# A change to a kernel

A Trainium2 kernel in Tile. Each change is traced through the code before it is run; then its result is given, and at the end why.

## The inputs

From the reference program:

~~~python
D_MODEL = 1024
BATCH = 1
SEQ = 512
DEPTH = 2
S5_WIDTH = D_MODEL // 2
S5_GROUP = 16
S5_GROUPS = S5_WIDTH // S5_GROUP
S5_STATE = 64
DT_MIN = 1e-3
DT_MAX = 1e-1
SB_WIDTH = D_MODEL - S5_WIDTH
SB_HEAD_DIM = 64
SB_HEADS = SB_WIDTH // SB_HEAD_DIM
SB_BLOCK = 128
EVEN_IN = S5_WIDTH + 3 * SB_WIDTH
CONV_WIDTH = D_MODEL
CONV_SIZE = 31
FFN_HIDDEN = 4 * D_MODEL
N_EVEN = (DEPTH + 1) // 2
N_ODD = DEPTH // 2
DEEPNORM_ALPHA = (2 * DEPTH) ** 0.25
DEEPNORM_BETA = (8 * DEPTH) ** -0.25
LN_EPS = 1e-5
kernel_name = "s5_stickbreak_conformer_deepnorm_hybrid"
~~~

The reference program's inputs, by name, type and shape:

~~~text
x: float32 [1, 512, 1024]
ln1_g: float32 [2, 1024]
ln1_b: float32 [2, 1024]
ln2_g: float32 [2, 1024]
ln2_b: float32 [2, 1024]
ffn_w1: float32 [2, 1024, 4096]
ffn_b1: float32 [2, 4096]
ffn_w2: float32 [2, 4096, 1024]
ffn_b2: float32 [2, 1024]
mix_w_in: float32 [1, 1024, 2048]
mix_b_in: float32 [1, 2048]
s5_lambda_re: float32 [1, 32, 64]
s5_lambda_im: float32 [1, 32, 64]
s5_log_dt: float32 [1, 32]
s5_b_re: float32 [1, 32, 64, 16]
s5_b_im: float32 [1, 32, 64, 16]
s5_c_re: float32 [1, 32, 16, 64]
s5_c_im: float32 [1, 32, 16, 64]
s5_d: float32 [1, 512]
s5_w_glu: float32 [1, 512, 1024]
s5_b_glu: float32 [1, 1024]
mix_w_out: float32 [1, 1024, 1024]
mix_b_out: float32 [1, 1024]
conv_w_pw1: float32 [1, 1024, 2048]
conv_b_pw1: float32 [1, 2048]
conv_w_dw: float32 [1, 31, 1024]
conv_b_dw: float32 [1, 1024]
conv_ln_g: float32 [1, 1024]
conv_ln_b: float32 [1, 1024]
conv_w_pw2: float32 [1, 1024, 1024]
conv_b_pw2: float32 [1, 1024]
~~~

## The kernel

This version passes the check below. Parts that the changes do not touch are left out, as marked.

~~~python
import math
from contextlib import ExitStack
import concourse.bass as bass
import concourse.tile as tile
from concourse import mybir
from concourse.masks import make_identity
from concourse._compat import with_exitstack
F32 = mybir.dt.float32
F32R = mybir.dt.float32r
I32 = mybir.dt.int32
AF = mybir.ActivationFunctionType
ALU = mybir.AluOpType
PSUM = bass.MemoryType.PSUM
P = 128
T = 512
H = 256
D = 1024
KT = D // P
ALPHA = 4.0 ** 0.25
EPS = 1e-5
MAGIC = 12582912.0
LOG2E = 1.4426950408889634
LN2HI = 0.693359375
LN2LO = -2.12194440e-4
INV2PI = 0.15915494309189535
C1 = 6.28125
C2 = 0.0019350051879882812
C3 = 3.0199159819e-07
TWOPI = 6.2831850
GELU_C = 0.7978845608028654
GELU_A = 0.044715
CONV = 31
PE_TAPS = ((2, 6, 8, 9, 11, 14, 13, 14), (10, 10, 10, 10, 10, 10, 13, 8))
TAIL = "P60 P70 V60 V70 G61 G71 N0 P71 P61 V61 V71 N1".split()
DBUFS = 6
SPLIT_TILES = 2
FFN_BLOCKS = ((8, 8, 8, 8), (8, 8, 6, 4, 6))
LEAD = 6
TOGETHER = {'fl1': 2}
LN_ON_V = "abcd"
KEEP_FROM = 8
AHEAD = (5, 4)
FJ = 3
BEFORE = (1, 3, 1, 2)
ATT = "sC0 sA0 sB0 sB1 wC0 wB0 sC1 wB1 vB sA1 wA0 wC1 vC wA1 vA"
MIX_BUFS = (3, 4, 1, 4, 3)
WARM = 24
QK_BUFS = (1, 1)
TABLES_FIRST = (0, 1, 2, 3)
ORDER = "q0 s0 y0 s1 y1 a0 rows q1 s2 y2 a1 s3 y3 q2 gelu a2 q3 glu a3".split()
class Weights:
    def __init__(self, tc, ahead):
        self.tc, self.nc, self.ahead = tc, tc.nc, ahead
        self.slots, self.units, self.raw, self.urgent, self.fence, self.hold = [], [], None, True, None, False
        self.done, self.got, self.chunk, self.ready, self.kept = 0, 0, {}, {}, {}
    def add_slots(self, pool, n):
        self.slots += [(pool, len(self.slots) + i) for i in range(n)]
    def fetch(self, i):
        key, src, nk, ncol, off, width = self.units[i]
        if key not in self.chunk:
            self.chunk[key] = self.raw.tile([P, nk, width], F32, tag="raw", name=f"raw{i}", bufs=2)
            self.nc.sync.dma_start(self.chunk[key], src)
    def prep_to(self, n):
        if self.urgent:
            with self.tc.high_priority():
                self._prep(n)
        else:
            self._prep(n)
    def _prep(self, n):
        nc = self.nc
        while self.done < min(n, len(self.units)):
            key, src, nk, ncol, off, width = self.units[self.done]
            if key[0] == "split":
                pool, s = self.slots[self.done % len(self.slots)]
                w = tuple(pool.tile([P, nk, ncol], F32R, tag=f"w{x}{s}", name=f"w{x}{self.done}", bufs=1) for x in ("hi", "lo"))
                for x, d in zip(w, self.kept[key[1]]):
                    nc.gpsimd.dma_start(x, d)
                self.ready[self.done] = w
                self.done += 1
                continue
            self.fetch(self.done)
            raw = self.chunk[key][:, :, off : off + ncol]
            pool, s = self.slots[self.done % len(self.slots)]
            hi = pool.tile([P, nk, ncol], F32R, tag=f"whi{s}", name=f"whi{self.done}", bufs=1)
            lo = pool.tile([P, nk, ncol], F32R, tag=f"wlo{s}", name=f"wlo{self.done}", bufs=1)
            if key[0] == "q":
                i0 = nc.scalar.mul(hi, raw, 0.125).ins
                i1 = nc.vector.scalar_tensor_tensor(lo, raw, 0.125, hi.bitcast(F32), op0=ALU.mult, op1=ALU.subtract).ins
            else:
                i0 = nc.scalar.copy(hi, raw).ins
                i1 = nc.vector.tensor_sub(lo, raw, hi.bitcast(F32)).ins
            if self.fence:
                self.tc.add_manual_dep(i0, self.fence[0], NOSYNC, reason="behind the layer norm")
                self.tc.add_manual_dep(i1, self.fence[1], NOSYNC, reason="behind the layer norm")
            self.ready[self.done] = (hi, lo)
            self.done += 1
    def keep(self, i):
        w = self.next()
        self.kept[i] = tuple(self.tc.dram_tile([P, *w[0].shape[1:]], F32, name=f"kept{x}{i}") for x in "hl")
        for x, d in zip(w, self.kept[i]):
            self.nc.sync.dma_start(d, x.bitcast(F32))
    def first(self):
        self._prep(1)
        self.got += 1
        return self.ready.pop(0)
    def next(self):
        self.prep_to(self.got + 1 + (0 if self.hold else self.ahead))
        r = self.ready.pop(self.got)
        self.got += 1
        return r
def units_of(name, w, k0, nk, cols, width):
    ncol = 1024 // nk
    out = []
    for c in cols:
        base = c // width * width
        src = w[k0 * P : (k0 + nk) * P, base : base + width].rearrange("(k p) n -> p k n", p=P)
        out.append(((name, k0, base), src, nk, ncol, c - base, width))
    return out
SET = {AF.Sin: "trig_and_small", AF.Exp: "natural_log_exp_and_others", AF.Ln: "natural_log_exp_and_others",
       AF.Tanh: "sigmoid_and_others", AF.Sigmoid: "sigmoid_and_others", AF.Silu: "silu_and_others",
       AF.Abs_reciprocal_sqrt: "abs_reciprocal_sqrt_and_small"}
NOSYNC = mybir.DependencyInfo(mybir.DependencyClass.NoSync, mybir.DependencyReason.DATA)
class Act:
    def __init__(self, tc):
        self.tc, self.nc, self.cur, self.load, self.run = tc, tc.nc, None, None, []
    def __call__(self, out, in_, func, **kw):
        want = SET.get(func)
        if want is None:
            return self.nc.scalar.activation(out, in_, func, **kw).ins
        if want != self.cur:
            load = self.nc.scalar.preload_act_table_set(want).ins
            for name in self.run:
                self.tc.add_manual_dep(load, name, NOSYNC, reason="table set")
            self.cur, self.load, self.run = want, load, []
        ins = self.nc.scalar.activation(out, in_, func, **kw).ins
        self.tc.add_manual_dep(ins, self.load.name, NOSYNC, reason="table set")
        self.run.append(ins.name)
@with_exitstack
def kernel_body(ctx: ExitStack, tc: tile.TileContext, a: dict, out: bass.AP):
    nc = tc.nc
    act = Act(tc)
    V, S, G, PE = nc.vector, nc.scalar, nc.gpsimd, nc.tensor
    cst = ctx.enter_context(tc.tile_pool(name="cst", bufs=1))
    pgp = ctx.enter_context(tc.tile_pool(name="pgp", bufs=1))
    def const(shape, name, dt=F32):
        return cst.tile(shape, dt, tag=name, name=name)
    def page(name, dt=F32R):
        return pgp.tile([P, T], dt, tag="pg", name=name, bufs=24)
    X = [const([P, T], f"X{j}") for j in range(KT)]
# ... lines 150 to 170 left out
    PV = const([P, nrow], "PV")
    bq8 = const([P, 4], "bq8")
    PB = const([P, 16], "PB")
    def pv(n, i):
        if n == "mix_b_in":
            return PB[:, i : i + 1]
        return PV[:, vrow[n] + i : vrow[n] + i + 1]
    def split(hi, lo, src):
        i0 = S.copy(hi, src).ins
        i1 = V.tensor_sub(lo, src, hi.bitcast(F32)).ins
        return i0.name, i1.name
    def gemm(ps, w, ksl, xs, c0, c1, start=True, stop=True):
        hi, lo = w
        n = len(xs)
        for k in range(n):
            xh, xl = xs[k]
            for i, (u, v) in enumerate(((hi, xh), (hi, xl), (lo, xh))):
                ins = PE.matmul(ps[:, c0:c1], u[:, k, ksl], v[:, c0:c1], start=start and k == 0 and i == 0,
                                stop=stop and k == n - 1 and i == 2).ins
        return ins
    wpool = ctx.enter_context(tc.tile_pool(name="mw", bufs=1))
    mix = ExitStack()
    mps = mix.enter_context(tc.tile_pool(name="mps", bufs=2, space=PSUM))
    att = mix.enter_context(tc.tile_pool(name="att", bufs=2))
    s5 = mix.enter_context(tc.tile_pool(name="s5", bufs=1))
    w_in, w_glu, w_out = a["mix_w_in"][0], a["s5_w_glu"][0], a["mix_w_out"][0]
    units = units_of("u", w_in, 0, 8, range(0, 512, 128), 128)
    for o in ORDER:
        if o[0] == "q":
            for s in range(1, 4):
                units += units_of("-qkv"[s], w_in, 0, 8, [512 * s + 128 * int(o[1])], 128)
        elif o == "glu":
            for j in range(2):
                units += units_of("glu", w_glu, 0, 4, [256 * j], 256)
                units += units_of("glu", w_glu, 0, 4, [512 + 256 * j], 256)
    units += units_of("mo", w_out, 0, 4, range(0, D, 256), 256)
    def psum(tag, name, bufs):
        return mps.tile([P, T], F32, tag=tag, name=name, bufs=bufs)
    def mm(name):
        return psum("mm", name, MIX_BUFS[0])
    def zz(name):
        return psum("z", name, MIX_BUFS[1])
    def s5ps(name):
        return psum("z", name, MIX_BUFS[1])
    nat = s5.tile([96, P], F32, tag="nat", name="nat")
    V.memset(nat, 0.0)
    brow = s5.tile([16, P], F32, tag="brow", name="brow")
    S.dma_start(nat[0:16, :], a["s5_lambda_re"][0].rearrange("(r g) n -> r (g n)", g=2))
    S.dma_start(nat[16:32, :], a["s5_lambda_im"][0].rearrange("(r g) n -> r (g n)", g=2))
    nsm = s5.tile([96, 34], F32, tag="nsm", name="nsm")
    S.dma_start(nsm[32:48, 0:2], a["s5_log_dt"][0].rearrange("(r g) -> r g", g=2))
    S.dma_start(nsm[64:80, 0:32], a["s5_d"][0].rearrange("(r f) -> r f", f=32))
    S.dma_start(brow, a["mix_b_in"].rearrange("a (r f) -> (a r) f", f=P))
    V.tensor_copy(nat[32:48].rearrange("r (g n) -> r g n", g=2), nsm[32:48, 0:2].unsqueeze(2).broadcast_to([16, 2, 64]))
    V.tensor_copy(nat[64:80].rearrange("r (t f) -> r t f", t=4), nsm[64:80, 0:32].unsqueeze(1).broadcast_to([16, 4, 32]))
    W = Weights(tc, 2)
    W.add_slots(wpool, 3)
    W.raw, W.units = s5, units
    with tc.high_priority():
        W.fetch(0)
    xin = []
    with tc.high_priority():
        for j in range(KT):
            tag, bufs = (("spt", MIX_BUFS[3]), ("wt", MIX_BUFS[4]), ("qh", 1))[(0, 1, 0, 1, 0, 1, 0, 2)[j]]
            xt = att.tile([P, 4, P], F32, tag=tag, name=f"xin{j}", bufs=bufs)
            nc.sync.dma_start(xt, a["x"][0][:, P * j : P * (j + 1)].rearrange("(b p) f -> p b f", p=P))
            xin.append(xt)
    W.fetch(1)
    Braw = s5.tile([P, 2, 16, 16], F32, tag="Braw", name="Braw")
    Craw = [s5.tile([P, 4, P], F32, tag="sp", name=f"Craw{i}", bufs=6) for i in range(2)]
    for i, n in enumerate(("re", "im")):
        nc.sync.dma_start(Braw[:, i], a[f"s5_b_{n}"][0].rearrange("(r g) n q -> (g n) r q", g=2))
        csrc = a[f"s5_c_{n}"][0].rearrange("(i g) p n -> (g p) i n", i=4)
        for h in range(2):
            nc.sync.dma_start(Craw[i][:, :, h * 64 : (h + 1) * 64], csrc)
    warm = psum("av", "warm", MIX_BUFS[2])
    for i in range(WARM):
        ready = PE.transpose(warm[:, :P], ident, ident).ins
    xs, w0, u0 = [], None, mm("u0")
    def u0_part(k, after):
        xh, xl = xs[k]
        for i, (u, v) in enumerate(((w0[0], xh), (w0[0], xl), (w0[1], xh))):
            ins = PE.matmul(u0, u[:, k], v, start=k == 0 and i == 0, stop=k == KT - 1 and i == 2).ins
            tc.add_manual_dep(ins, after, NOSYNC, reason="order of the first products")
            after = ins.name
        return ins
    u0_last = ready
    for j in range(KT):
        ps = (mm if j % 2 else s5ps)(f"xT{j}")
        for b in range(4):
            ins = PE.transpose(ps[:, b * P : (b + 1) * P], xin[j][:, b, :], ident).ins
            if j == 0 or j > 2:
                tc.add_manual_dep(ins, u0_last.name, NOSYNC, reason="order of the first products")
        xh, xl = page(f"x0h{j}"), page(f"x0l{j}")
        with tc.high_priority():
            W.fence = split(xh, xl, ps)
            if j == 0:
                W.fence = None
                w0 = W.first()
        S.copy(X[j], ps)
        xs.append((xh, xl))
        if j > 1:
            u0_last = u0_part(j - 2, ins.name)
        if j == 2:
            parp = zz("parp")
            ins = PE.transpose(parp[:, :96], nat, ident[:96, :96]).ins
            tc.add_manual_dep(ins, u0_last.name, NOSYNC, reason="order of the first products")
            PE.transpose(parp[:, 96:112], brow, ident[:16, :16])
            par = s5.tile([P, 96], F32, tag="par", name="par")
            V.tensor_copy(par, parp[:, :96])
            V.tensor_copy(PB, parp[:, 96:112])
            V.tensor_scalar(bq8, PB[:, 4:8], 0.125, None, op0=ALU.mult)
    for k in (KT - 2, KT - 1):
        u0_last = u0_part(k, u0_last.name)
    W.prep_to(3)
    W.fence = None
    LR, LI, LDT, DD = par[:, 0:16], par[:, 16:32], par[:, 32:48], par[:, 64:80]
    cnt = [0]
    def small(w=16, dt=F32):
        cnt[0] += 1
        return s5.tile([P, w], dt, tag=f"sm{cnt[0]}", name=f"sm{cnt[0]}")
    def ts(o, x, s1, s2, op0, op1):
        V.tensor_scalar(o, x, s1, s2, op0=op0, op1=op1)
        return o
    def tt(o, x, y, op):
        V.tensor_tensor(o, x, y, op=op)
        return o
    def stt(o, x, s, y, op0, op1):
        V.scalar_tensor_tensor(o, x, s, y, op0=op0, op1=op1)
        return o
    def exps(x):
        xc = ts(small(), x, -87.0, 88.0, ALU.max, ALU.min)
        k = ts(small(), xc, LOG2E, MAGIC, ALU.mult, ALU.add)
        ts(k, k, MAGIC, None, ALU.subtract, ALU.bypass)
        r = stt(small(), k, -LN2HI, xc, ALU.mult, ALU.add)
        stt(r, k, -LN2LO, r, ALU.mult, ALU.add)
        s = ts(small(), r, 1.0 / math.factorial(8), None, ALU.mult, ALU.bypass)
        for n in range(7, 0, -1):
            stt(s, s, 1.0 / math.factorial(n), r, ALU.add, ALU.mult)
        ki = ts(small(16, I32), k, 127.0, 8388608.0, ALU.add, ALU.mult)
        p2 = ki.bitcast(F32)
        e = stt(small(), s, 1.0, p2, ALU.add, ALU.mult)
        m = tt(small(), s, p2, ALU.mult)
        em1 = stt(small(), p2, -1.0, m, ALU.add, ALU.add)
        return e, em1
    ts(LR, LR, -1e-4, None, ALU.min, ALU.bypass)
    dt, _ = exps(LDT)
    er, em1 = exps(tt(small(), LR, dt, ALU.mult))
    th = tt(small(), LI, dt, ALU.mult)
    kk = ts(small(), th, INV2PI, MAGIC, ALU.mult, ALU.add)
    ts(kk, kk, MAGIC, None, ALU.subtract, ALU.bypass)
    for c in (C1, C2, C3):
        stt(th, kk, -c, th, ALU.mult, ALU.add)
    sn, cs, ab = small(), small(), small()
    act(sn, th, AF.Sin, scale=0.5)
    act(ab, th, AF.Abs)
    act(cs, ab, AF.Sin, bias=hpi_c, scale=-0.5)
    t1 = tt(small(), er, sn, ALU.mult)
    mi = stt(small(), t1, 2.0, cs, ALU.mult, ALU.mult)
    tt(t1, t1, sn, ALU.mult)
    mr = stt(small(), t1, -2.0, em1, ALU.mult, ALU.add)
    d2, t2 = small(), small()
    tt(d2, LR, LR, ALU.mult)
# ... lines 334 to 342 left out
    tt(t2, mr, LI, ALU.mult)
    tt(ci, ci, t2, ALU.subtract)
    tt(ci, ci, d2, ALU.mult)
    PW = s5.tile([P, 2, 5, 16], F32, tag="PW", name="PW")
    V.memset(PW[:, 0, 0, :], 1.0)
    V.memset(PW[:, 1, 0, :], 0.0)
    ts(PW[:, 0, 1, :], mr, 1.0, None, ALU.add, ALU.bypass)
    V.tensor_copy(PW[:, 1, 1, :], mi)
    def cmul(oR, oI, xR, xI, yR, yI, shape):
        m = [s5.tile(shape, F32, tag=f"cm{len(shape)}{i}", name="cm") for i in range(2)]
        tt(m[0], xR, yR, ALU.mult)
        tt(m[1], xI, yI, ALU.mult)
        oR(m[0], m[1])
        tt(m[0], xR, yI, ALU.mult)
        tt(m[1], xI, yR, ALU.mult)
        oI(m[0], m[1])
    def sub_to(o):
        return lambda x, y: tt(o, x, y, ALU.subtract)
    def add_to(o):
        return lambda x, y: tt(o, x, y, ALU.add)
    for k in (2, 3, 4):
        h = 1 if k < 4 else 2
        cmul(sub_to(PW[:, 0, k, :]), add_to(PW[:, 1, k, :]), PW[:, 0, k - h, :], PW[:, 1, k - h, :],
             PW[:, 0, h, :], PW[:, 1, h, :], [P, 16])
    EE = s5.tile([P, 2, 4, 16], F32, tag="EE", name="EE")
    crb, cib = cr.unsqueeze(1).broadcast_to([P, 4, 16]), ci.unsqueeze(1).broadcast_to([P, 4, 16])
    def rev(o, op):
        def f(x, y):
            for k in range(4):
                tt(o[:, 3 - k, :], x[:, k, :], y[:, k, :], op)
        return f
    cmul(rev(EE[:, 0], ALU.subtract), rev(EE[:, 1], ALU.add), PW[:, 0, 0:4, :], PW[:, 1, 0:4, :], crb, cib, [P, 4, 16])
    r4, u4, uh, ul = small(), small(), small(), small()
    tt(r4, er, er, ALU.mult)
    tt(r4, r4, r4, ALU.mult)
    ts(u4, th, 4.0 * INV2PI, None, ALU.mult, ALU.bypass)
    ts(kk, u4, MAGIC, MAGIC, ALU.add, ALU.subtract)
    tt(u4, u4, kk, ALU.subtract)
    ts(uh, u4, 4096.0, MAGIC, ALU.mult, ALU.add)
    ts(uh, uh, MAGIC, 1.0 / 4096.0, ALU.subtract, ALU.mult)
    tt(ul, u4, uh, ALU.subtract)
    cii = s5.tile([P, P], I32, tag="cii", name="cii")
    G.iota(cii, pattern=[[1, P]], base=0, channel_multiplier=0)
    cix = s5.tile([P, P], F32, tag="cix", name="cix")
    V.tensor_copy(cix, cii)
    def q4(x, q):
        return x[:, 4 * q : 4 * q + 4]
    def spage(name, tag="sp", bufs=6):
        return s5.tile([P, 4, P], F32, tag=tag, name=name, bufs=bufs)
    tabs = []
    def tables(q):
        fa, fb, fr = spage(f"fa{q}"), spage(f"fb{q}"), spage(f"fr{q}")
        for r in range(4):
            k = 4 * q + r
            act(fa[:, r], cix, AF.Copy, scale=uh[:, k : k + 1])
            act(fb[:, r], cix, AF.Copy, scale=ul[:, k : k + 1])
        ts(fr, fa, MAGIC, MAGIC, ALU.add, ALU.subtract)
        V.tensor_tensor(fa, fa, fr, op=ALU.subtract)
        V.tensor_tensor(fa, fa, fb, op=ALU.add)
        ts(fr, fa, MAGIC, MAGIC, ALU.add, ALU.subtract)
        V.tensor_tensor(fa, fa, fr, op=ALU.subtract)
        tc_, ts_ = spage(f"tc{q}", "tabc", 4), spage(f"ts{q}", "tabs", 4)
        act(ts_, fa, AF.Sin, scale=TWOPI)
        act(fb, fa, AF.Abs)
        act(tc_, fb, AF.Sin, bias=hpi_c, scale=-TWOPI)
        tabs.append((tc_, ts_))
    for q in TABLES_FIRST:
        tables(q)
    Gx = s5.tile([P, 2, 4, 4, 2, 16], F32, tag="Gx", name="Gx")
    Cx = s5.tile([P, 2, 4, 5, 2, 16], F32, tag="Cx", name="Cx")
    Tx = s5.tile([P, 4, P], F32, tag="Tx", name="Tx")
    Sx = s5.tile([P, 2, 4, P], F32, tag="Sx", name="Sx")
    for t_ in (Gx, Cx, Tx, Sx):
        G.memset(t_, 0.0)
    U = s5.tile([P, 16, P], F32, tag="U", name="U")
    vv = []
    def halves(o, op, neg=False):
        def f(x, y):
            for h in range(2):
                hp = slice(h * 64, h * 64 + 64)
                dst = o[hp, :, :, h, :]
                if neg:
                    stt(dst, x[hp], -1.0, y[hp], ALU.mult, op)
                else:
                    tt(dst, x[hp], y[hp], op)
        return f
    def s5_states(q):
        bR, bI = (q4(Braw[:, i], q).unsqueeze(2).broadcast_to([P, 4, 4, 16]) for i in range(2))
        eR, eI = (EE[:, i, :, 4 * q : 4 * q + 4].rearrange("p t r -> p r t").unsqueeze(3).broadcast_to([P, 4, 4, 16])
                  for i in range(2))
        cmul(halves(Gx[:, 0], ALU.subtract), halves(Gx[:, 1], ALU.add), eR, eI, bR, bI, [P, 4, 4, 16])
        cR, cI = (q4(Cd[:, i], q).unsqueeze(2).broadcast_to([P, 4, 5, 16]) for i in range(2))
        pR, pI = (PW[:, i, :, 4 * q : 4 * q + 4].rearrange("p t r -> p r t").unsqueeze(3).broadcast_to([P, 4, 5, 16])
                  for i in range(2))
        cmul(halves(Cx[:, 0], ALU.subtract), halves(Cx[:, 1], ALU.subtract, True), pR, pI, cR, cI, [P, 4, 5, 16])
        gt = []
        for i in range(2):
            gp = s5ps(f"gp{q}{i}")
            for r in range(4):
                PE.transpose(gp[:, r * P : (r + 1) * P], Gx[:, i, r].rearrange("p t g q -> p (t g q)"), ident)
            g_ = spage(f"gt{q}{i}", f"gt{i}", 1)
            S.copy(g_, gp.rearrange("p (r c) -> p r c", r=4))
            gt.append(g_)
        tp = s5ps(f"tp{q}")
        for r in range(4):
            for t in range(4):
                for i in range(2):
                    PE.matmul(tp[32 * t : 32 * t + 32, r * P + 32 * t : (r + 1) * P],
                              Gx[:, i, r, 3].rearrange("p g q -> p (g q)"),
                              Cx[:, i, r, 0 : 4 - t].rearrange("p t g q -> p (t g q)"),
                              start=i == 0, stop=i == 1, tile_position=(0, 32 * t))
        tpv = tp.rearrange("p (r c) -> p r c", r=4)
        for t in range(4):
            pp = slice(32 * t, 32 * t + 32)
            S.copy(Tx[pp, :, 32 * t :], tpv[pp, :, 32 * t :])
        co, si = tabs[q]
        vR, vI = s5ps(f"vR{q}"), s5ps(f"vI{q}")
        for r in range(4):
            PE.matmul(vR[:, r * P : (r + 1) * P], gt[0][:, r], U[:, 4 * q + r], start=True, stop=True)
        for r in range(4):
            PE.matmul(vI[:, r * P : (r + 1) * P], gt[1][:, r], U[:, 4 * q + r], start=True, stop=True)
        vRv, vIv = (x.rearrange("p (r c) -> p r c", r=4) for x in (vR, vI))
        m1, m2, m3, m4 = (spage(f"m{k}{q}") for k in range(4))
# ... lines 466 to 469 left out
        tt(m1, m1, m2, ALU.add)
        tt(m3, m3, m4, ALU.subtract)
        dk = spage(f"dk{q}")
        G.affine_select(dk, q4(r4, q).unsqueeze(2).broadcast_to([P, 4, P]), pattern=[[0, 4], [1, P]],
# ... lines 474 to 481 left out
        tt(n2, m2, si, ALU.mult)
        tt(Sx[:, 0, :, 1:], m1[:, :, : P - 1], n1[:, :, : P - 1], ALU.subtract)
        tt(Sx[:, 1, :, 1:], m3[:, :, : P - 1], n2[:, :, : P - 1], ALU.add)
    def s5_outputs(q):
        yp = s5ps(f"yp{q}")
        for r in range(4):
            o = yp[:, r * P : (r + 1) * P]
            PE.matmul(o, Tx[:, r], U[:, 4 * q + r], start=True, stop=False)
            for i in range(2):
                PE.matmul(o, Cx[:, i, r, 1:5].rearrange("p t g q -> p (t g q)"), Sx[:, i, r], start=False, stop=i == 1)
        for r in range(4):
            stt(U[:, 4 * q + r], U[:, 4 * q + r], DD[:, 4 * q + r : 4 * q + r + 1], yp[:, r * P : (r + 1) * P], ALU.mult, ALU.add)
        vv.append(U[:, 4 * q : 4 * q + 4])
    proj_last = []
    Cd = s5.tile([P, 2, 16, 16], F32, tag="Cd", name="Cd")
    def c_states(last):
        with tc.issue_after(last):
            for i in range(2):
                cp = zz(f"cp{i}")
                for b in range(4):
                    PE.transpose(cp[:, b * P : (b + 1) * P], Craw[i][:, b, :], ident)
                cv = cp.rearrange("p (r g q) -> p r g q", g=2, q=16)
                for h in range(2):
                    hp = slice(h * 64, h * 64 + 64)
                    V.tensor_copy(Cd[hp, i], cv[hp, :, h, :])
    def in_proj(tile_i, name):
        w = W.next()
        ps = mm(name)
        proj_last[:] = [gemm(ps, w, slice(0, P), xs, 0, T)]
        return ps, pv("mix_b_in", tile_i)
    Ud = [tc.dram_tile([P, T], F32, name=f"Ud{j}") for j in range(4)]
    for j in range(4):
        ps, b = in_proj(j, f"u{j}") if j else (u0, pv("mix_b_in", 0))
        if j == 1:
            c_states(proj_last[0])
        up = att.tile([P, T], F32, tag="wt", name=f"ue{j}", bufs=MIX_BUFS[4])
        act(up.rearrange("p (t c) -> p c t", t=4), ps.rearrange("p (c t) -> p c t", t=4), AF.Identity, bias=b)
        nc.sync.dma_start(Ud[j], up)
        for t in range(4):
            nc.sync.dma_start(U[32 * t : 32 * t + 32, 4 * j : 4 * j + 4, :],
                              Ud[j].rearrange("(r f) (t c) -> t f r c", r=4, t=4)[t])
    def rows_to_columns():
        rows = s5.tile([P, 2, P], F32, tag="sp", name="rows", bufs=6)
        G.memset(rows, 0.0)
        for n in vecs:
            src = a[n].rearrange("a (r f) -> (a r) f", f=P)
            r0, m = vrow[n], a[n].shape[0] * a[n].shape[1] // P
            done = 0
            while done < m:
                half, at = divmod(r0 + done, P)
                c = min(m - done, P - at)
                nc.sync.dma_start(rows[at : at + c, half, :], src[done : done + c])
                done += c
        pvp = zz("pvp")
        for i in range(2):
            PE.transpose(pvp[:, i * P : (i + 1) * P], rows[:, i, :], ident)
        V.tensor_copy(PV, pvp[:, :nrow])
    def qkv(p):
        r = []
        for s, n in enumerate("qkv"):
            ps, b = in_proj(4 + 4 * s + p, f"{n}{p}")
            if s == 2:
                t_ = att.tile([P, T], F32, tag=n, name=f"{n}{p}")
                act(t_, ps, AF.Identity, bias=b)
            else:
                b = b if s else bq8[:, p : p + 1]
                t_ = tuple(att.tile([P, T], F32R, tag=n + x, name=f"{n}{x}{p}", bufs=QK_BUFS[s]) for x in "hl")
                act(t_[0], ps, AF.Identity, bias=b)
                stt(t_[1], ps, b, t_[0].bitcast(F32), ALU.add, ALU.subtract)
            r.append(t_)
        return r
    cat = [None] * KT
    def attention(p, q_, k_, v_):
        vps = zz(f"vt{p}")
        for b in range(4):
            PE.transpose(vps[:, b * P : (b + 1) * P], v_[:, b * P : (b + 1) * P], ident)
        vt = att.tile([P, 4, P], F32, tag="vt", name=f"vt{p}")
        S.copy(vt, vps.rearrange("p (b c) -> p b c", b=4))
        av = psum("av", f"av{p}", MIX_BUFS[2])
        groups = {}
        for h in range(2):
            groups[f"A{h}"] = ((h, 0, 0),)
            groups[f"B{h}"] = ((h, 1, 0), (h, 3, 384))
            groups[f"C{h}"] = ((h, 2, 0),)
        at = {(h, kb): (g, o) for g, bl in groups.items() for h, kb, o in bl}
        diag = {"A": slice(0, 1), "B": slice(0, 4, 3), "C": slice(0, 1)}
        zs, sps, ws_, summed = {}, {}, {}, [0, 0]
        def mask(x, g):
            x = x.rearrange("p (b c) -> p b c", c=P)[:, diag[g[0]], :]
            return G.affine_select(x, x, pattern=[[0, x.shape[1]], [1, P]], compare_op=ALU.is_gt, fill=0.0,
                                   base=0, channel_multiplier=-1).ins.name
        def scores(g):
            z = zs[g] = zz(f"z{p}{g}")
            for h, kb, o in groups[g]:
                R = slice(64 * h, 64 * h + 64)
                for i, (u, v) in enumerate(((0, 0), (0, 1), (1, 0))):
                    ins = PE.matmul(z[:, o : o + T - P * kb], k_[u][R, P * kb : P * kb + P], q_[v][R, P * kb :],
                                    start=o == 0 and i == 0, stop=i == 2, skip_group_check=True).ins
                    if o or i:
                        tc.add_manual_dep(ins, opened, NOSYNC, reason="the bank's first product")
                    opened = ins.name
            n = H if g[0] == "C" else T
            z = z[:, :n]
            sp = att.tile([P, T], F32, tag="spt", name=f"sp{p}{g}", bufs=MIX_BUFS[3])[:, :n]
            act(sp, z, AF.Abs)
            act(sp, sp, AF.Exp, scale=-1.0)
            act(sp, sp, AF.Ln, bias=1.0)
            stt(sp, z, 0.0, sp, ALU.max, ALU.add)
            mask(sp, g)
            hi = att.tile([P, n], F32R, tag=f"sh{g[0]}", name=f"sh{p}{g}", bufs=1)
            lo = att.tile([P, n], F32R, tag=f"sl{g[0]}", name=f"sl{p}{g}", bufs=1)
            split(hi, lo, sp)
            sps[g] = (hi, lo)
        def weigh(g):
            for h, kb, o in groups[g]:
                for k2 in range(3, kb - 1, -1):
                    g2, o2 = at[h, k2]
                    n = T - P * k2
                    for i in range(2):
                        PE.matmul(zs[g][:, o + P * (k2 - kb) : o + P * (k2 - kb) + n], tri if k2 == kb else negs,
                                  sps[g2][i][:, o2 : o2 + n], start=False, stop=k2 == kb and i == 1, skip_group_check=True)
            n = H if g[0] == "C" else T
            w_ = att.tile([P, T], F32, tag="wt", name=f"w{p}{g}", bufs=MIX_BUFS[4])[:, :n]
            act(w_, zs[g][:, :n], AF.Exp)
            ws_[g] = w_, mask(w_, g)
        def values(c):
            for (_, kb, o), _ in zip(groups[c + "0"], groups[c + "1"]):
                for h in range(2):
                    R = slice(64 * h, 64 * h + 64)
                    summed[h] += 1
                    ins = PE.matmul(av[R, P * kb :], vt[:, kb, R], ws_[f"{c}{h}"][0][:, o : o + T - P * kb],
                                    start=summed[h] == 1, stop=summed[h] == 4, skip_group_check=True).ins
                    tc.add_manual_dep(ins, ws_[f"{c}{1 - h}"][1], NOSYNC, reason="both heads together")
        for x in ATT.split():
            {"s": scores, "w": weigh, "v": values}[x[0]](x[1:])
        ch, cl = page(f"ch{p}"), page(f"cl{p}")
        split(ch, cl, av)
        cat[4 + p] = (ch, cl)
    ys = []
    def gelu():
        Yd = [tc.dram_tile([P, T], F32, name=f"Yd{j}") for j in range(4)]
        for q in range(4):
            g1 = spage(f"g1{q}")
            act(g1, vv[q], AF.Square)
            ts(g1, g1, GELU_A, 1.0, ALU.mult, ALU.add)
            tt(g1, g1, vv[q], ALU.mult)
            act(g1, g1, AF.Tanh, scale=GELU_C)
            stt(g1, g1, 1.0, vv[q], ALU.add, ALU.mult)
            for t in range(4):
                nc.sync.dma_start(Yd[q].rearrange("(r f) (t c) -> t f r c", r=4, t=4)[t], g1[32 * t : 32 * t + 32])
            yf = att.tile([P, T], F32, tag="wt", name=f"yf{q}", bufs=MIX_BUFS[4])
            nc.sync.dma_start(yf, Yd[q])
            yh, yl = page(f"yh{q}"), page(f"yl{q}")
            act(yh, yf, AF.Copy, scale=0.5)
            stt(yl, yf, 0.5, yh.bitcast(F32), ALU.mult, ALU.subtract)
            ys.append((yh, yl))
    def glu():
        for j in range(2):
            wv, wg = W.next(), W.next()
            for i in range(2):
                m, sl = 2 * j + i, slice(i * P, (i + 1) * P)
                pg_, pv_ = mm(f"gg{m}"), mm(f"gv{m}")
                gemm(pg_, wg, sl, ys, 0, T)
                gemm(pv_, wv, sl, ys, 0, T)
                sg = spage(f"sg{m}").rearrange("p r c -> p (r c)")
                act(sg, pg_, AF.Sigmoid, bias=pv("s5_b_glu", 4 + m))
                o = spage(f"go{m}").rearrange("p r c -> p (r c)")
                stt(sg, pv_, pv("s5_b_glu", m), sg, ALU.add, ALU.mult)
                V.tensor_copy(o.rearrange("p (c t) -> p t c", t=4), sg.rearrange("p (t c) -> p t c", t=4))
                ch, cl = page(f"gh{m}"), page(f"gl{m}")
# ... lines 652 to 654 left out
    for o in ORDER:
# ... lines 656 to 667 left out
        elif o == "gelu":
            gelu()
        else:
            glu()
    def accum(nps, xk, name, ncol, first=True, cols=((0, T),), keep=lambda j: ()):
        nj = ncol // P
        ws = []
        for c0, c1 in cols:
            for j in range(KT):
                if len(ws) <= j // nj:
                    ws.append(W.next())
                ps = nps(f"ac{name}{c0}{j}")
                gemm(ps, ws[j // nj], slice((j % nj) * P, (j % nj + 1) * P), xk, c0, c1)
                x = X[j][:, c0:c1]
                if first:
                    stt(x, x, ALPHA, ps[:, c0:c1], ALU.mult, ALU.add)
                else:
                    tt(x, x, ps[:, c0:c1], ALU.add)
                for k in keep(j):
# ... lines 687 to 689 left out
    wp2 = ctx.enter_context(tc.tile_pool(name="w2", bufs=1))
    hid = ctx.enter_context(tc.tile_pool(name="hid", bufs=1))
    nps_ = ctx.enter_context(tc.tile_pool(name="nps", bufs=6, space=PSUM))
    sps_ = ctx.enter_context(tc.tile_pool(name="stp", bufs=2, space=PSUM))
    HALVES = ((0, H), (H, T))
    PAD = CONV - 1
    def nps(name):
        return nps_.tile([P, T], F32, tag="n", name=name)
    def stp(name):
        return sps_.tile([P, T], F32, tag="st", name=name)
    def hpage(name, dt=F32R, w=T):
        return hid.tile([P, PAD + T + 2], dt, tag="hid", name=name, bufs=16)[:, :w]
    def tmp(name, dt=F32):
        return hid.tile([P, T], dt, tag="tmp", name=name, bufs=8)
    def new_x(name):
        return [(page(f"{name}h{j}"), page(f"{name}l{j}")) for j in range(KT)]
# ... lines 706 to 714 left out
    for layer in range(2):
        if layer:
            units += [(("split", i), None, 8, 128, 0, 0) for i in range(24 + LEAD)]
        k0 = 0
        for nb in FFN_BLOCKS[layer]:
            for m in range(k0, k0 + nb, 4):
                units += units_of(f"f1{layer}", a["ffn_w1"][layer], 0, 8, range(max(m, LEAD * layer) * P, min(m + 4, k0 + nb) * P, 128), 256)
                if layer == 0 and m >= KEEP_FROM:
                    keep_at["f", m + 3] = kept[n : n + 2]
                    units += [later[i] for i in kept[n : n + 2]]
                    n += 2
            for j in range(0, KT, 4) if layer == 0 else ():
                units += units_of("f20", a["ffn_w2"][0], k0, nb, range(j * P, (j + 4) * P, 128), 256)
                if k0 + nb < 32:
                    m = 4 if j else 2
                    keep_at["a", k0, j + 3] = kept[n : n + m]
                    units += [later[i] for i in kept[n : n + m]]
                    n += m
            if layer == 0:
                pass
            else:
                for c in (0, 512):
                    for k in range(k0, k0 + nb, 2):
# ... lines 738 to 740 left out
    W.raw, W.urgent, W.ahead = wp2, False, 5
    W.units += units
    class LN:
        def __init__(self, name):
            self.n, self.s = name, {}
        def add(self, j, ys, c0, c1):
            if j == 1:
                self.s[c0] = tmp(f"s{self.n}{c0}")[:, c0:c1]
            if j:
                (V if j == KT - 1 or self.n in LN_ON_V else G).tensor_tensor(self.s[c0], ys[0][:, c0:c1] if j == 1 else self.s[c0], ys[j][:, c0:c1], op=ALU.add)
        def colmean(self, srcs, c0, c1, nm, other):
            last = other() if other else None
            ps = stp(f"{nm}p{self.n}{c0}")[:, c0:c1]
            with tc.issue_after(last) if last else ExitStack():
                for i, src in enumerate(srcs):
                    PE.matmul(ps, ones, src, start=i == 0, stop=i == len(srcs) - 1)
            return ps
        def norm(self, ys, c0, c1, others=(None, None)):
            mu = self.colmean([self.s[c0]], c0, c1, "m", others[0])
            sq = []
            for j, y in enumerate(ys):
                tt(y[:, c0:c1], y[:, c0:c1], mu, ALU.subtract)
                sq.append(tmp(f"sq{self.n}{c0}{j}")[:, c0:c1])
                act(sq[j], y[:, c0:c1], AF.Square)
            for j in range(0, KT, 2):
                tt(sq[j], sq[j], sq[j + 1], ALU.add)
            var = self.colmean(sq[::2], c0, c1, "v", others[1])
            r, t_ = tmp(f"r{self.n}{c0}")[:, c0:c1], tmp(f"t{self.n}{c0}")[:, c0:c1]
            rsqrt(r, t_, var)
            return r
    def rsqrt(r, t_, var):
        act(r, var, AF.Abs_reciprocal_sqrt, bias=eps_c)
        stt(t_, var, EPS, r, ALU.add, ALU.mult)
        tt(t_, t_, r, ALU.mult)
        stt(r, t_, -3.0, r, ALU.add, ALU.mult)
    def ln_to_x(ln, c0, c1, g, b, xs, others):
        r = ln.norm(X, c0, c1, others)
        for j in range(KT):
            y, (xh, xl) = X[j][:, c0:c1], (t_[:, c0:c1] for t_ in xs[j])
            stt(y, y, pv(g[0], g[1] + j), r, ALU.mult, ALU.mult)
            bj = pv(b[0], b[1] + j)
            la = act(xh, y, AF.Identity, bias=bj)
            lv = V.scalar_tensor_tensor(xl, y, bj, xh.bitcast(F32), op0=ALU.add, op1=ALU.subtract).ins
        W.fence = (la.name, lv.name)
    def res_bias(name, b, nxt):
        o = const([P, KT], name)
        stt(o, PV[:, vrow[b[0]] + b[1] : vrow[b[0]] + b[1] + KT], ALPHA,
            PV[:, vrow[nxt[0]] + nxt[1] : vrow[nxt[0]] + nxt[1] + KT], ALU.mult, ALU.add)
        return o
    class Tail:
        def __init__(self, xk, ln, bias):
            self.xk, self.ln, self.bias, self.done = xk, ln, bias, 0
            self.ws = [W.next() for _ in range(len(xk))]
            W.fence = None
        def run(self, n):
            nj = KT // len(self.xk)
            for _ in range(n):
                h, j = divmod(self.done, KT)
                c0, c1 = HALVES[h]
                ps = nps(f"tl{self.ln.n}{c0}{j}")
                last = gemm(ps, self.ws[j // nj], slice((j % nj) * P, (j % nj + 1) * P), self.xk, c0, c1)
                x = X[j][:, c0:c1]
                if self.bias is None:
                    tt(x, ps[:, c0:c1], x, ALU.add)
                else:
                    stt(x, ps[:, c0:c1], self.bias[:, j : j + 1], x, ALU.add, ALU.add)
                self.ln.add(j, X, c0, c1)
                self.done += 1
            return last
    class Lead:
        def __init__(self, n, xs, name):
            self.n, self.xs, self.name, self.held = n, xs, name, []
        def run(self, n):
            for _ in range(n):
                W.hold = True
                self.held.append((W.next(), nps(f"{self.name}{len(self.held)}")))
                W.hold = False
                w, ps = self.held[-1]
                last = gemm(ps, w, slice(0, P), self.xs, *HALVES[0])
            return last
        def finish(self):
            self.run(self.n - len(self.held))
            n, (c0, c1) = TOGETHER.get(self.name, 0), HALVES[1]
            for k, (xh, xl) in enumerate(self.xs):
                for (hi, lo), ps in self.held[:n]:
                    for i, (u, v) in enumerate(((hi, xh), (hi, xl), (lo, xh))):
                        PE.matmul(ps[:, c0:c1], u[:, k, :], v[:, c0:c1], start=k == 0 and i == 0, stop=k == KT - 1 and i == 2)
            for w, ps in self.held[n:]:
                gemm(ps, w, slice(0, P), self.xs, c0, c1)
            W.prep_to(W.got + 2)
            W.fence = None
            return [ps for _, ps in self.held]
    def tail_norm_lead(xk, name, bias, g, b, lead_n, lead_name):
        ln = LN(name)
        t = Tail(xk, ln, bias)
        t.run(KT)
        xs = new_x(f"x{name}")
        lead = Lead(lead_n, xs, lead_name)
        ln_to_x(ln, *HALVES[0], g, b, xs, [lambda n=n: t.run(n) for n in BEFORE[:2]])
        t.run(2 * KT - t.done)
        ln_to_x(ln, *HALVES[1], g, b, xs, [lambda n=n: lead.run(n) for n in BEFORE[2:]])
        return xs, lead.finish()
    def ffn1(layer, bi, k0, nb, xs, fps, first=()):
        hs = []
        for i in range(nb):
# ... lines 846 to 866 left out
    xs, first = tail_norm_lead(cat[4:8], "a", rb[0], ("ln1_g", 0), ("ln1_b", 0), LEAD, "fl0")
    wdw = hid.tile([P, KT, CONV], F32, tag="wdw", name="wdw")
    wdh = hid.tile([P, KT, CONV], F32R, tag="wdh", name="wdh")
    wdl = hid.tile([P, KT, CONV], F32, tag="wdl", name="wdl")
    def taps():
        for f in range(2):
            wn = tmp(f"wn{f}")[:CONV]
            nc.sync.dma_start(wn, a["conv_w_dw"][0][:, f * T : (f + 1) * T])
            ps = stp(f"wd{f}")
            for i in range(4):
                PE.transpose(ps[:, i * 32 : i * 32 + CONV], wn[:, i * P : (i + 1) * P], ident[:CONV, :CONV])
            V.tensor_copy(wdw[:, 4 * f : 4 * f + 4, :], ps[:, :P].rearrange("p (i t) -> p i t", t=32)[:, :, :CONV])
        V.tensor_copy(wdh, wdw)
        V.tensor_sub(wdl, wdw, wdh.bitcast(F32))
# ... lines 881 to 888 left out
    xs, first = tail_norm_lead(hs, "b", rb[1], ("ln2_g", 0), ("ln2_b", 0), 4, "pl")
# ... lines 890 to 905 left out
        hp, hh, hl = hps[j]
# ... lines 907 to 911 left out
    def taps_pe(j, c0=0, c1=T):
        _, hh, hl = hps[j]
        if c0 == 0:
            cps[j] = nps(f"cv{j}")
        n = PE_TAPS[c0 > 0][j]
        for t in range(n):
            dh = hid.tile([P, P], F32R, tag="dh", name=f"dh{j}{t}", bufs=DBUFS)
            dl = hid.tile([P, P], F32R, tag="dl", name=f"dl{j}{t}", bufs=DBUFS)
            act(dh, ident, AF.Copy, scale=wdh.bitcast(F32)[:, j, t : t + 1])
            act(dl, ident, AF.Copy, scale=wdl[:, j, t : t + 1])
            for i, (u, v) in enumerate(((dh, hh), (dh, hl), (dl, hh))):
                PE.matmul(cps[j][:, c0:c1], u, v[:, t + c0 : t + c1], start=t == 0 and i == 0, stop=t == n - 1 and i == 2)
# ... lines 924 to 931 left out
        opened = act(z, hp[:, t + c0 : t + c1], AF.Copy, scale=wdw[:, j, t : t + 1])
# ... lines 933 to 940 left out
    cs_, ws, ps = None, [None] * KT, [None] * KT
# ... lines 942 to 950 left out
        opened = taps_dve(j)
# ... lines 952 to 978 left out
    xs, first = tail_norm_lead(cs_, "d", None, ("ln1_g", 8), ("ln1_b", 8), LEAD, "fl1")
    XT = [None] * KT
    def residual():
        for j in range(KT):
            tt(X[j], xs[j][0].bitcast(F32), xs[j][1].bitcast(F32), ALU.add)
            act(X[j], X[j], AF.Identity, bias=pv("ffn_b2", 8 + j), scale=ALPHA)
        for f in range(2):
            pss = [nps(f"xt{b}{f}") for b in range(4)]
            for b in range(4):
                for i in range(4):
                    PE.transpose(pss[b][:, i * P : (i + 1) * P], X[4 * f + i][:, b * P : (b + 1) * P], ident)
            for b in range(4):
                XT[2 * b + f] = X[4 * f + b]
                S.copy(X[4 * f + b], pss[b])
    def ffn2_tok(ps, hs, b, ws, f):
        nk = len(hs)
        for k in range(nk):
            hh, hl = (t_[:, b * P : (b + 1) * P] for t_ in hs[k])
            wh, wl = (t_[:, k % 2, :] for t_ in ws[k // 2])
            for i, (u, v) in enumerate(((hh, wh), (hl, wh), (hh, wl))):
                PE.matmul(ps, u, v, start=k == 0 and i == 0, stop=k == nk - 1 and i == 2)
# ... lines 1000 to 1024 left out
    for t_ in gb[:2]:
        act(t_, t_, AF.Copy, scale=-0.5)
    ws = [[W.next() for _ in range(nb // 2)] for _ in range(2)]
    moments = {}
    def block(b):
        st = hid.tile([P, 2, 6], F32, tag="bst", name=f"bst{b}", bufs=2)
        mv = hid.tile([P, 4], F32, tag="bmv", name=f"bmv{b}", bufs=2)
        for f in range(2):
            ps = nps(f"h{b}{f}")
            ffn2_tok(ps, hs, b, ws[f], f)
            tt(XT[2 * b + f], XT[2 * b + f], ps, ALU.add)
            V.bn_stats(st[:, f, :], XT[2 * b + f])
        V.bn_aggr(mv[:, 0:2], st)
        rsqrt(mv[:, 2:3], mv[:, 3:4], mv[:, 1:2])
        moments[b] = mv
    def finish(b):
        mv = moments[b]
        ys = [XT[2 * b + f] for f in range(2)]
        for f, y in enumerate(ys):
            stt(y, y, mv[:, 0:1], gb[f], ALU.subtract, ALU.mult)
        for f, y in enumerate(ys):
            stt(y, y, mv[:, 2:3], gb[2 + f], ALU.mult, ALU.add)
            nc.sync.dma_start(out[0][b * P : (b + 1) * P, T * f : T * (f + 1)], y)
# ... lines 1048 to 1052 left out
_INS = ["x", "ln1_g", "ln1_b", "ln2_g", "ln2_b", "ffn_w1", "ffn_b1", "ffn_w2", "ffn_b2", "mix_w_in", "mix_b_in",
# ... lines 1054 to 1056 left out
def kernel(**inputs):
# ... lines 1058 to 1064 left out
    for name in _INS:
        v = _np.ascontiguousarray(inputs[name])
        arrays[f"in_{name}_dram"] = v
        args[name] = nc.dram_tensor(f"in_{name}_dram", v.shape, _mybir.dt.from_np(v.dtype), kind="ExternalInput").ap()
    o = nc.dram_tensor("out_0_dram", (1, 512, 1024), _mybir.dt.float32, kind="ExternalOutput").ap()
# ... lines 1070 to 1074 left out
~~~

## The check

Each version is built for the chip and then run in the instruction-level simulator with its race detector on. The run must end, and the outputs must be finite and agree with the reference within bounds. A version can fail by a data race, a semaphore race, a deadlock, NaN or inf, wrong values, a read of memory that it has not written, or a refusal by the build. The simulator fills memory that was never written with NaN and refuses most reads of bytes that still belong to an earlier tile. Tile gives a tile its slot at its first write; tiles of one tag take their slots in the order in which the code first writes them, while other ready work may be reordered; a deadlock over slots is found when the kernel is built.

## Change 1, to the kernel above

~~~diff
--- before.py
+++ after.py
@@ -42,10 +42,11 @@
 AHEAD = (5, 4)
 FJ = 3
 BEFORE = (1, 3, 1, 2)
-ATT = "sC0 sA0 sB0 sB1 wC0 wB0 sC1 wB1 vB sA1 wA0 wC1 vC wA1 vA"
-MIX_BUFS = (3, 4, 1, 4, 3)
+ATT = "sC sB wC0 wB0 wC1 sA wB1 vB wA0 vC wA1 vA"
+MIX_BUFS = (3, 4, 1, 3, 3)
 WARM = 24
 QK_BUFS = (1, 1)
+SP_BUFS = {"A": 1, "B": 2, "C": 2}
 TABLES_FIRST = (0, 1, 2, 3)
 ORDER = "q0 s0 y0 s1 y1 a0 rows q1 s2 y2 a1 s3 y3 q2 gelu a2 q3 glu a3".split()
 class Weights:
@@ -231,7 +232,7 @@
     xin = []
     with tc.high_priority():
         for j in range(KT):
-            tag, bufs = (("spt", MIX_BUFS[3]), ("wt", MIX_BUFS[4]), ("qh", 1))[(0, 1, 0, 1, 0, 1, 0, 2)[j]]
+            tag, bufs = (("spt", MIX_BUFS[3]), ("wt", MIX_BUFS[4]), ("q", 1))[(0, 1, 0, 1, 0, 1, 0, 2)[j]]
             xt = att.tile([P, 4, P], F32, tag=tag, name=f"xin{j}", bufs=bufs)
             nc.sync.dma_start(xt, a["x"][0][:, P * j : P * (j + 1)].rearrange("(b p) f -> p b f", p=P))
             xin.append(xt)
@@ -540,14 +541,8 @@
         r = []
         for s, n in enumerate("qkv"):
             ps, b = in_proj(4 + 4 * s + p, f"{n}{p}")
-            if s == 2:
-                t_ = att.tile([P, T], F32, tag=n, name=f"{n}{p}")
-                act(t_, ps, AF.Identity, bias=b)
-            else:
-                b = b if s else bq8[:, p : p + 1]
-                t_ = tuple(att.tile([P, T], F32R, tag=n + x, name=f"{n}{x}{p}", bufs=QK_BUFS[s]) for x in "hl")
-                act(t_[0], ps, AF.Identity, bias=b)
-                stt(t_[1], ps, b, t_[0].bitcast(F32), ALU.add, ALU.subtract)
+            t_ = att.tile([P, T], F32, tag=n, name=f"{n}{p}", bufs=2 if s == 2 else QK_BUFS[s])
+            act(t_, ps, AF.Identity, bias=b if s else bq8[:, p : p + 1])
             r.append(t_)
         return r
     cat = [None] * KT
@@ -570,26 +565,31 @@
             x = x.rearrange("p (b c) -> p b c", c=P)[:, diag[g[0]], :]
             return G.affine_select(x, x, pattern=[[0, x.shape[1]], [1, P]], compare_op=ALU.is_gt, fill=0.0,
                                    base=0, channel_multiplier=-1).ins.name
-        def scores(g):
-            z = zs[g] = zz(f"z{p}{g}")
-            for h, kb, o in groups[g]:
-                R = slice(64 * h, 64 * h + 64)
-                for i, (u, v) in enumerate(((0, 0), (0, 1), (1, 0))):
-                    ins = PE.matmul(z[:, o : o + T - P * kb], k_[u][R, P * kb : P * kb + P], q_[v][R, P * kb :],
-                                    start=o == 0 and i == 0, stop=i == 2, skip_group_check=True).ins
-                    if o or i:
-                        tc.add_manual_dep(ins, opened, NOSYNC, reason="the bank's first product")
-                    opened = ins.name
+        def scores(c):
+            for h in range(2):
+                zs[f"{c}{h}"] = zz(f"z{p}{c}{h}")
+            before = None
+            for pair in zip(groups[c + "0"], groups[c + "1"]):
+                for h, kb, o in pair:
+                    R = slice(64 * h, 64 * h + 64)
+                    ins = PE.matmul(zs[f"{c}{h}"][:, o : o + T - P * kb], k_[R, P * kb : P * kb + P], q_[R, P * kb :],
+                                    start=o == 0, stop=True, skip_group_check=True).ins
+                    if before:
+                        tc.add_manual_dep(ins, before, NOSYNC, reason="both heads in turn")
+                    before = ins.name
+            for h in range(2):
+                softened(f"{c}{h}")
+        def softened(g):
             n = H if g[0] == "C" else T
-            z = z[:, :n]
+            z = zs[g][:, :n]
             sp = att.tile([P, T], F32, tag="spt", name=f"sp{p}{g}", bufs=MIX_BUFS[3])[:, :n]
             act(sp, z, AF.Abs)
             act(sp, sp, AF.Exp, scale=-1.0)
             act(sp, sp, AF.Ln, bias=1.0)
             stt(sp, z, 0.0, sp, ALU.max, ALU.add)
             mask(sp, g)
-            hi = att.tile([P, n], F32R, tag=f"sh{g[0]}", name=f"sh{p}{g}", bufs=1)
-            lo = att.tile([P, n], F32R, tag=f"sl{g[0]}", name=f"sl{p}{g}", bufs=1)
+            hi = att.tile([P, n], F32R, tag=f"sh{g[0]}", name=f"sh{p}{g}", bufs=SP_BUFS[g[0]])
+            lo = att.tile([P, n], F32R, tag=f"sl{g[0]}", name=f"sl{p}{g}", bufs=SP_BUFS[g[0]])
             split(hi, lo, sp)
             sps[g] = (hi, lo)
         def weigh(g):
~~~

### Trace

1. The diff, hunk by hunk.
 - Constants: `ATT` becomes "sC sB wC0 wB0 wC1 sA wB1 vB wA0 vC wA1 vA". `MIX_BUFS[3]` (tag "spt") goes from 4 to 3, and `MIX_BUFS[4]` (tag "wt") stays 3. `SP_BUFS` is new.
 - `xin`: the last load moves from tag "qh" to tag "q".
 - `qkv`: q and k become single F32 tiles, tags "q" and "k", instead of F32R hi/lo pairs.
 - `scores` takes a letter, writes both heads' z banks in turn with one product each, then calls `softened` per head.
 - Tags "shA/slA" keep 1 slot; "shB/slB" and "shC/slC" get 2.

2. Input loads. Tags run spt, wt, spt, wt, spt, wt, spt, q for j = 0..7, so "spt" gets j = 0, 2, 4, 6 with 3 slots. Does `xin6` hang? It waits for `xin0`, whose readers are the four transposes of j = 0. Those need only `xin0`, `ident`, a PSUM tile and their place behind the warm-up transposes. `W.fetch(0)` comes ahead of it, so `W.first()` has its raw weights. Nothing in the j = 0 transposes needs the later loads on the sync queue (`xin7`, `W.fetch(1)`). The "wt" loads are three into three slots. This closes at `PE.transpose(ps[:, b * P : (b + 1) * P], xin[j][:, b, :], ident)`.

3. Tag "q" with one slot: `xin7` is [128, 4, 128] F32, 2048 bytes per partition, and `q0` is [128, 512] F32, the same. Both pass `bufs=1`. `q0` waits for the j = 7 transposes, which do not need q. Closed.

4. `qkv` values. q uses `bq8`, which is 0.125 times the bias, and the unit "q" still scales its weights by 0.125 in `_prep`. For k and v, `b if s else bq8` gives `pv("mix_b_in", ...)`. Each tile is written whole by `act(t_, ps, AF.Identity, bias=...)` before any read. The score product now takes F32 on both sides, as the `values` product already does with `vt` and `w_`. Operands start at partition 0 or 64 on both sides, and widths are 512 or less. Legal.

5. Score banks. For B, the pair loop issues (h0, kb1, o=0), (h1, kb1, o=0), (h0, kb3, o=384), (h1, kb3, o=384). `start=o == 0` clears each head's bank bits once, and the product at o = 384 then finds clear bits and overwrites. The `before` edges hold this order. The Trainium skill (the PSUM page) says a first matmul clears bits over the bank for the quadrants written, here the whole of z's 128 partitions, so later `weigh` products with `start=False` accumulate on set bits. Closed.

6. Space. q/k: four 2 KiB tiles become two, minus 4 KiB. "spt": minus 2 KiB. shB, slB: plus 4 KiB. shC, slC (256 columns, 1 KiB each): plus 2 KiB. Net 0; no refusal follows.

7. z slots, `MIX_BUFS[1]` = 4. `vt` takes one and gives it back after `S.copy`. sC takes zC0, zC1 and sB takes zB0, zB1: four held. sA wants zA0 and zA1. Before it in the code stand wC0, wB0 and wC1, whose exponentials end the use of zC0, zB0 and zC1. Three slots come back for two tiles, provided those three exponentials get their outputs. That leads to "wt" in step 9.

8. sp slots. spC0, spC1, spB0 fill the three "spt" slots; spB1 waits for the split of C0, which depends on nothing later. For A, with one slot, the split of A1 waits for shA0's readers. With `g2, o2 = at[h, k2]` and kb = 0 as the only case reaching block 0, only wA0 reads it. wA0 needs zA0, B0, C0 and A0, never A1. So the A slot by itself makes no circle, though wA0 must also get a "wt" slot.

9. w slots, tag "wt", 3. Each `weigh` allocates `w_ = att.tile([P, T], F32, tag="wt", ..., bufs=MIX_BUFS[4])` and writes it first at `act(w_, zs[g][:, :n], AF.Exp)`. It is read by its own mask and then by `values` of its letter. Walk the new order for p = 0:
 - wC0: wt slot 1, held for vC.
 - wB0: wt slot 2, held for vB.
 - wC1: wt slot 3, held for vC.
 - wB1: a fourth tile, with no `values` call yet.
 Which slot can come back for wB1? wB0 ends with vB; wC0 and wC1 end with vC.

10. Can vB finish without wB1? `values("B")` loops both heads: for kb = 1, h = 0 reads `ws_["B0"]` and h = 1 reads `ws_["B1"]`. The h = 0 product also carries `tc.add_manual_dep(ins, ws_[f"{c}{1 - h}"][1], ...)`, an edge from the mask of B1. So no vB product is schedulable before wB1 is written and masked; wB0 cannot be released first.

11. Can vC run ahead of vB and free wC0 and wC1? Both write `av`. vB writes `av[R, 128:]` and `av[R, 384:]`; vC writes `av[R, 256:]`, overlapping. For each head vB's first product carries `start=summed[h] == 1`, and vC's is the third, accumulating with `start=False`. Tile tracks write-after-write on the same tile, so vC depends on vB's products on those columns. Reordering is open only to ready work, and vC is not ready. vC therefore waits on vB, vB on wB1, wB1 on a slot that only vB or vC frees. The circle closes.

12. Does the old order meet the same circle? It runs wC0, wB0, wB1, vB: three held, then vB frees two; wA0 and wC1 bring it to three; vC frees two; wA1 fits. Its peak is 3, which agrees with the constant 3. The new order places wC1 before wB1, peak 4. Other "wt" users (`ue`, `yf`, `xin`) can only occupy slots, not add any.

13. The remaining places. `mask` still returns an instruction name into `ws_[g][1]`; both letters' entries exist in Python before `values` reads them, so no key error precedes the build's scheduling. The exponentials of wA0 and wA1, and vC and vA, are never reached by the scheduler.

14. Forecast. Steps 9 to 11 give a slot deadlock on every schedule in the first attention pair: four live "wt" tiles, three slots, and each release tied to the unwritten fourth. It is found when the kernel is built, ahead of any values, race or read question. The other changes in steps 2 to 8 close without a fault.

Verdict before the run: it deadlocks (chance of passing: 3 in 100).

### Result

The version deadlocked.

~~~text
DeadlockException: Deadlock detected!
Tile w0B1_1133 (needed by I-1134, InstActivation from kernel.py::136) is waiting for a slot of tag 'wt' of pool 'att' (bufs=3); all of that tag's slots are held by w0B0_1091, w0C0_1080, w0C1_1098.
Tile q2_1712 (needed by I-1713, InstActivation from kernel.py::130) is waiting for a slot of tag 'q' of pool 'att' (bufs=1); all of that tag's slots are held by q1_1221.
Tile k2_1745 (needed by I-1746, InstActivation from kernel.py::130) is waiting for a slot of tag 'k' of pool 'att' (bufs=1); all of that tag's slots are held by k1_1254.
Tile whi17_2070 (needed by I-2072, InstTensorCopy from kernel.py::91) is waiting for a slot of tag 'whi2' of pool 'mw' (bufs=1); all of that tag's slots are held by whi14_1749.
Tile z1C1_1418 (needed by I-1420, InstMatmult from kernel.py::575) is waiting for a slot of tag 'z' of pool 'mps' (bufs=4); all of that tag's slots are held by z0A0_1101, z0A1_1102, z0B1_1051, z1C0_1417.
Tile k3_2041 (needed by I-2042, InstMatmult from kernel.py::189) is waiting for a slot of tag 'mm' of pool 'mps' (bufs=3); all of that tag's slots are held by k2_1720, q2_1687, q3_2008.
Tile raw19_2107 (needed by I-2108, InstDMACopy from kernel.py::63) is waiting for a slot of tag 'raw' of pool 's5' (bufs=2); all of that tag's slots are held by raw17_2068, raw18_2101.
Tile whi18_2103 (needed by I-2105, InstTensorCopy from kernel.py::91) is waiting for a slot of tag 'whi0' of pool 'mw' (bufs=1); all of that tag's slots are held by whi15_2004.
If the tiles on a line above must be live at the same time, raise bufs= for their tag or give some of them another tag.
  line 1070, in kernel: with _tile.TileContext(nc) as tc:
~~~

## Trying a fix

Steps 9 to 11 found this fault: `w0B1` asks for a fourth "wt" slot while `w0B0`, `w0C0` and `w0C1` hold all three. A repair must place `wC1` behind `vB`; moving it needs no fourth 2 KiB slot in the budget of step 6.

~~~diff
--- before.py
+++ after.py
@@ -43,5 +43,5 @@
 FJ = 3
 BEFORE = (1, 3, 1, 2)
-ATT = "sC sB wC0 wB0 wC1 sA wB1 vB wA0 vC wA1 vA"
+ATT = "sC sB wC0 wB0 sA wB1 vB wC1 wA0 vC wA1 vA"
 MIX_BUFS = (3, 4, 1, 3, 3)
 WARM = 24
~~~

The live "wt" tiles are now C0, B0, B1; after vB, C0, C1, A0; after vC, A0, A1: never above three. The risk is tag "z", where C1 now stays live across `sA`. wC0 and wB0 free two of its four slots, just enough for zA0 and zA1. The single A slot waits on wA0 only, which needs neither A1 nor wA1. No space is added. A hidden fault in the F32 products or in the space total remains possible. Chance of passing: 88 in 100.

The patched version passed the check.

The run confirms that the new order ends the slot deadlock with three "wt" slots; the patched version was not run on a chip. The patch cures the fault and gives up only `wC1`'s place ahead of `sA` and `vB`. "A repair must place `wC1` behind `vB`" is too strong: placing `vC` right behind `wC1`, with both ahead of `wB0`, also breaks the circle, with three slots.

## Why change 1 failed

The rule that decides the case is that a slot returns only after its tile's last access, read or write. It follows from the code and the message. A `weigh` tile ends its use at `values` of its letter, and `values` also waits for the other head's mask.

The original order kept to three live "wt" tiles because `wC1` stood after `vB`. The waits listed below the first are consistent with the stalled pair; the message does not trace each one.

On a chip. The build stops while the instructions are being ordered, so no program exists and nothing reaches a chip.

The trace in hindsight. The forecast of a deadlock was right, and steps 9 to 11 decided it. Recounting gives a peak of 3 for the original order, 4 for the changed one and 3 for the patched version, and a net space change of 0 KiB. The patched version keeps the merged q and k tiles, the paired scores, `SP_BUFS` and three "spt" slots, so its pass supports the closures in steps 2 to 6 and 8 as a whole; no run tested any of them alone. Step 7 counts with `wC1` ahead of `sA`, which the patched version does not keep; the message bears it out, since `z0A0` and `z0A1` hold slots there. No second fault showed.

To carry over. When a change reorders steps that take slots of one tag, walk the new order and count live tiles against `bufs`. Release a tile only where its last access can really run, including manual edges and writes to a shared accumulator.
